# A change to a kernel

A Trainium2 kernel in raw Bass. Each change is traced through the code before it is run; then its result is given, and at the end why.

## The inputs

From the reference program:

~~~python
D_MODEL = 1024
BATCH = 1
SEQ = 256
DEPTH = 2
HEAD_DIM = 64
N_Q_A = 16
N_KV_A = 2
GROUP_A = N_Q_A // N_KV_A
WINDOW = 128
BLOCK = 128
N_H_B = 16
ROT_DIM = HEAD_DIM // 4
ROPE_THETA = 500000.0
D_FF = -(-8 * D_MODEL // (3 * 256)) * 256
N_MIXERS = 2
N_A = (DEPTH + 1) // 2
N_B = DEPTH // 2
QKV_A = (N_Q_A + 2 * N_KV_A) * HEAD_DIM
QKV_B = 3 * N_H_B * HEAD_DIM
EPS = 1e-6
DEPTH_2 = 1
D_MIX = D_MODEL
D_A = D_MIX // 2
D_B = D_MIX - D_A
N_HEADS_A = 8
HEAD_DIM_A = D_A // N_HEADS_A
N_GROUPS_B = 8
GROUP_DIM_B = D_B // N_GROUPS_B
CHUNK = 128
CONV_WIDTH = 31
D_IN = 2 * D_A + 2 * D_B
D_FF_2 = -(-8 * D_MODEL // (3 * 256)) * 256
N_MOD = 6
_drawn_inputs = setup_inputs
def setup_inputs(seed=0):
    out = dict(first_inputs(seed))
    for name, value in second_inputs(seed + 1).items():
        if name != "x":
            out[name + "_2"] = value
    return out
def setup_inputs(seed=0):
    import zlib
    import numpy as np
    out = dict(_drawn_inputs(seed))
    spreads = {}
    factors = {'ada_b': 3.793,
     'norm1_g': 4.121,
     'q_norm_a': 8.0,
     'k_norm_a': 8.0,
     'sinks_a': 6.178,
     'b_in_2': 6.057,
     'a_ln_g_2': 18.811,
     'a_ln_b_2': 43.473,
     'b_conv_b_2': 4.953,
     'b_gn_g_2': 7.866,
     'b_gn_b_2': 40.211,
     'out_norm_a_g_2': 3.547,
     'out_norm_b_g_2': 2.994,
     'a_spatial_b_2': 4.201,
     'norm2_g_2': 4.137,
     'ada_f_b_2': 2.717}
    for name, (base, spread) in spreads.items():
        noise = np.random.default_rng([zlib.crc32(name.encode()), seed]).standard_normal(out[name].shape)
        drawn = base * np.exp(spread * noise) if base else spread * noise
        out[name] = __import__('jax').numpy.asarray(drawn.astype(out[name].dtype))
    for name, factor in factors.items():
        out[name] = (out[name] * factor).astype(out[name].dtype)
    return out
~~~

## The kernel

This version passes the check below. Parts that the changes do not touch are left out, as marked.

~~~python
from contextlib import ExitStack
import numpy as np
import concourse.bass as bass
from concourse import mybir
F32 = mybir.dt.float32
F32R = mybir.dt.float32r
BF16 = mybir.dt.bfloat16
I32 = mybir.dt.int32
ALU = mybir.AluOpType
ACT = mybir.ActivationFunctionType
AX_X = mybir.AxisListType.X
P = 128
D = 1024
T = 256
KT = D // P
HD = 64
# ... lines 17 to 35 left out
    at, out = 0, {}
# ... lines 37 to 41 left out
U0 = starts(UNITS)
# ... lines 43 to 50 left out
MODS_BY_NORM = [4, 10, 16, 22, 28, 34, 40]
MODS_BY_OUT = [6, 18, 30]
MODS_BY_DOWN = [12, 24, 36]
# ... lines 54 to 59 stand in the diff
        ("norm1_g", 16), ("q_norm_a", 1), ("k_norm_a", 1), ("conv_rest", 4 * DVE_TAPS),
        ("gap2", P - 18 - 4 * DVE_TAPS), ("conv_sets", 16 * SETS)]
COL = starts(ROWS)
N_ROWS = sum(n for _, n in ROWS)
ROW_TILES = -(-N_ROWS // P)
# ... lines 65 to 85 left out
C_INVF, C_ROPE, C_KEEP, C_EPS, C_HALFPI, C_ONE = range(6)
# ... lines 87 to 99 left out
    for base in (0, HD):
# ... lines 101 to 124 left out
def build(nc, a, out):
    ctx = ExitStack()
    with ctx:
        def sb(name, shape, dt=F32, stack=ctx):
            return stack.enter_context(nc.sbuf_tensor(name, shape, dt))
        def ps(name, shape):
            return ctx.enter_context(nc.psum_tensor(name, shape, F32))
        def sem(name):
            return ctx.enter_context(nc.semaphore(name))
        RAW = sb("RAW", [P, 4, 2048])
        WH = sb("WH", [P, 4, 2048], F32R)
        WL = sb("WL", [P, 4, 2048], F32R)
        ADA = sb("ADA", [P, 2, 4, 512])
        ACC = sb("ACC", [P, 2, 512])
        X = sb("X", [P, KT, T])
        XH = sb("XH", [P, KT, T], F32R)
        XL = sb("XL", [P, KT, T], F32R)
# ... lines 142 to 157 left out
        s1 = ExitStack()
        with s1:
            VROWS = sb("VROWS", [P, ROW_TILES, P], F32, s1)
            CROWS = sb("CROWS", [2 * KT, P], F32, s1)
            CTMP = sb("CTMP", [P, T_W], F32, s1)
            POSI = sb("POSI", [P, T], I32, s1)
            ANG = sb("ANG", [P, 4, T], F32, s1)
            COS = sb("COS", [P, T], F32, s1)
            SIN = sb("SIN", [P, T], F32, s1)
            SINK = sb("SINK", [P, 2, 16], F32, s1)
            NSINK = sb("NSINK", [P, 2, 16], F32, s1)
            with ExitStack() as s0:
                ADA3 = sb("ADA3", [P, KT, 512], F32, s0)
            QA = sb("QA", [P, 9, T], F32, s1)
# ... lines 172 to 180 stand in the diff
            PT = sb("PT", [P, 2, 2, 384], F32, s1)
            SM = sb("SM", [P, 2, 6, 4], F32, s1)
            RS_SUM = sb("RS_SUM", [P, 2, 4], F32, s1)
        s2 = ExitStack()
        with s2:
# ... lines 186 to 192 left out
            OH = sb("OH", [P, KT // 2, T], F32R, s2)
            OL = sb("OL", [P, KT // 2, T], F32R, s2)
        s3 = ExitStack()
        with s3:
# ... lines 197 to 203 left out
            BSB = sb("BSB", [P, 4, P], F32, s3)
# ... lines 205 to 227 left out
        M = ps("M", [P, 8, T])
        AUX = ps("AUX", [P, 8, T])
        MB = M[:, :, :].rearrange("p (b h) t -> p b (h t)", h=2)
        AB4 = AUX[:, :, :].rearrange("p (b h) t -> p b (h t)", h=2)
        ADP = AUX[:, 6, 0:16]
# ... lines 233 to 238 stand in the diff
        YS_WIDTH = T + SPAN
        YS_NEAR = min(4096 // YS_WIDTH - 12, 4)
        def shifted(rows, r, j0, j1):
# ... lines 242 to 246 left out
        def tap_weights(j):
            if j < 2:
                rows = DG[:, j, :]
            elif j == 2:
# ... lines 251 to 259 left out
        def cc(i):
            return CONST[:, K0["cols"] + i:K0["cols"] + i + 1]
# ... lines 262 to 266 left out
        IDENT, BLK, ONES, TNEG, ONEG = (kc(n) for n in ("ident", "blk", "ones", "tneg", "oneg"))
        XTOK = TMP[:, :, :].rearrange("p (m a) t -> p m (a t)", m=2)
        landed = [sem(f"landed{i}") for i in range(4)]
        h_ready, l_ready, w_used, bank_done = sem("h_ready"), sem("l_ready"), sem("w_used"), sem("bank_done")
        a_landed = [sem(f"a_landed{i}") for i in range(2)]
        early_landed = [[sem(f"early_landed{i}_{h}") for h in range(2)] for i in range(len(EARLY))]
        a_rows, a_chain, acc_red, mod_ready, acc_turned, part_ready = (
            sem(n) for n in ("a_rows", "a_chain", "acc_red", "mod_ready", "acc_turned", "part_ready"))
        x_ready, sq_ready, sq_sum, ssq_ready, std_ready = (sem(n) for n in ("x_ready", "sq_ready", "sq_sum", "ssq_ready", "std_ready"))
        rstd_ready, rstd_spread, coef_ready, t_ready = (sem(n) for n in ("rstd_ready", "rstd_spread", "coef_ready", "t_ready"))
        hh_ready, xin_ready = sem("hh_ready"), sem("xin_ready")
        uh_ready, ul_ready, rb_ready, bi_ready, first_scaled = (sem(n) for n in ("uh_ready", "ul_ready", "rb_ready", "bi_ready", "first_scaled"))
        silu_ready, midf_ready, midh_ready, mid_ready = (sem(n) for n in ("silu_ready", "midf_ready", "midh_ready", "mid_ready"))
        kv_landed = [sem(f"kv_landed{h}") for h in range(2)]
        kv_high, kv_low_ready, xn_ready, xn_turned, xv_ready = (
            sem(n) for n in ("kv_high", "kv_low_ready", "xn_ready", "xn_turned", "xv_ready"))
        crows_in, const_in, rest_in, early_rows_in, late_rows_in, x_in, pos_in, misc_in = (
            sem(n) for n in ("crows_in", "const_in", "rest_in", "early_rows_in", "late_rows_in", "x_in", "pos_in", "misc_in"))
# ... lines 285 to 292 stand in the diff
            sem(n) for n in ("qb_ev", "sb_z", "sb_zp", "sb_az", "sb_ex", "sb_ln", "sb_sp", "sb_e", "sb_a", "sb_o"))
        mx_in, mx_tril, mx_wt_t, mx_wt, mx_pad, mx_sg, mx_y0, cv_c, dg_ready, ys_in, tap_done, ug_ready = (
            sem(n) for n in ("mx_in", "mx_tril", "mx_wt_t", "mx_wt", "mx_pad", "mx_sg", "mx_y0", "cv_c", "dg_ready", "ys_in", "tap_done", "ug_ready"))
        cent_ready, gn_copied = sem("cent_ready"), sem("gn_copied")
        v_x, v_g, v_mu, v_c, v_s2, v_sd, v_rs, v_n, v_b = (sem(n) for n in ("v_x", "v_g", "v_mu", "v_c", "v_s2", "v_sd", "v_rs", "v_n", "v_b"))
        gn_c, gn_sq, gn_var, gn_std, gn_rs, gn_spread, gn_n, yb_ready = (
            sem(n) for n in ("gn_c", "gn_sq", "gn_var", "gn_std", "gn_rs", "gn_spread", "gn_n", "yb_ready"))
        sp_done, ya_t, ya_ready = sem("sp_done"), sem("ya_t"), sem("ya_ready")
        on_sq, on_ssq, on_std, on_rs, on_spread, on_t = (sem(n) for n in ("on_sq", "on_ssq", "on_std", "on_rs", "on_spread", "on_t"))
        xo_ready, o_turned, o_copied, o_stored = (sem(n) for n in ("xo_ready", "o_turned", "o_copied", "o_stored"))
        row_out, row_in = sem("row_out"), sem("row_in")
# ... lines 304 to 312 left out
        qkv_a_src, wo_a_src = kp(a["wqkv_a"][0]), kp(a["wo_a"][0])
# ... lines 314 to 318 left out
        def slot(base, k):
            return (base + k) % 4
# ... lines 321 to 348 left out
        def _(sp):
# ... lines 350 to 362 left out
            def ada_block(b):
                ada_load(ada_src[b // 12], 512 * (b % 12), b)
# ... lines 365 to 369 left out
            def load_square(base, k, src, col, half=None):
                unit_free(base, k)
                s, t0 = slot(base, k), 4 * (k % 2 if half is None else half)
                for q in range(2):
                    sp.dma_start(RAW[:, s, 1024 * q:1024 * q + 1024].rearrange("p (t n) -> p t n", t=2),
                                 src[:, t0 + 2 * q:t0 + 2 * q + 2, col:col + 512]).then_inc(landed[s], 16)
# ... lines 376 to 433 left out
                sp.dma_start(RAW[:, 0, 1024 * q:1024 * q + 1024].rearrange("p (t n) -> p t n", t=4),
                             qkv_a_src[:, 4 * q:4 * q + 4, D:D + 256]).then_inc(kv_landed[q], 16)
            for k in range(3):
# ... lines 437 to 446 stand in the diff
                for k in range(2):
                    load_square(U0["qkv_b"], 2 * g + k, qkv_b_src, QKV_B_COLS[g])
                if g in (1, 4):
                    ada_block(QKV_B_BLOCKS[g // 3])
            for k in range(4):
                if k == 2:
                    ada_block(QKV_B_BLOCKS[2])
                load_square(U0["wo_b"], k, wo_b_src, 512 * (k % 2), k // 2)
            feed_forward(1)
            for g in range(4):
                for k in range(2):
                    load_square(U0["w_in"], 2 * g + k, in_src, IN_COLS[g])
# ... lines 459 to 469 left out
        def _(pool):
# ... lines 471 to 475 left out
            def square_sum(n):
# ... lines 477 to 479 left out
                pool.tensor_tensor(SQS[:, :], TMP[:, 0, :], TMP[:, 1, :], ALU.add).then_inc(sq_sum, 1)
                for j in range(2, 5):
# ... lines 482 to 487 stand in the diff
            pool.dma_start(WSP[:, :, :], a["a_spatial_w_2"][0].rearrange("h t s -> t h s")).then_inc(mx_in, 16)
            pool.dma_start(TRIL[:, :], a["tril"]).then_inc(mx_in, 16)
            for e in range(2):
                pool.dma_start(BSB[HD * e:HD * e + HD, :, :],
                               a["a_spatial_b_2"][0].rearrange("(j e) t -> e j t", e=2)[e].partition_broadcast(HD)).then_inc(mx_in, 16)
# ... lines 493 to 503 left out
        def _(act):
# ... lines 505 to 508 left out
            def high(base, k, i=0):
                s = slot(base, k)
                act.wait_ge(landed[s], landed_by(base, k, i))
                if base + k >= 4:
                    act.wait_ge(w_used, base + k - 3 + 4 * i)
                act.activation(WH[:, s, :], RAW[:, s, :], ACT.Copy).then_inc(h_ready, 1)
# ... lines 515 to 617 left out
            def kv_half(h, ready):
                act.wait_ge(kv_landed[h], 16)
                at = slice(1024 * h, 1024 * h + 1024)
                act.activation(WH[:, 0, at], RAW[:, 0, at], ACT.Copy).then_inc(ready, 1)
            for j in range(KT):
                act.wait_ge(xn_turned, j // 2 + 1)
                act.activation(TMP[:, j, :], XN[j], ACT.Copy).then_inc(t_ready, 1)
# ... lines 625 to 628 left out
            for j in range(KT):
                act.activation(XH[:, j, :], TMP[:, j, :], ACT.Identity, scale=COEF[:, j:j + 1], bias=mod(0, 0, j)).then_inc(hh_ready, 1)
# ... lines 631 to 633 left out
                high(U0["qkv_a"], k)
            def qa_take(i):
                if i == 0:
# ... lines 637 to 645 stand in the diff
                rows = QA[:, 8, :] if i == 0 else QN[:, i % 4, :]
                gain = vc("k_norm_a" if i == 0 else "q_norm_a", 0)
                act.activation(rows, M[:, QA_PRODUCT[i], :], ACT.Copy, scale=gain).then_inc(qa_gain, 1)
# ... lines 649 to 655 stand in the diff
            qa_roots(0)
            act.wait_ge(v_turned, 1)
            act.activation(VA[:, :, :], M[:, 1, :].rearrange("p (m d) -> p m d", m=2), ACT.Copy).then_inc(va_ready, 1)
            act.wait_ge(rows_turned, 2)
            columns(LATE_ROWS)
            high(U0["qkv_a"], 4)
            act.wait_ge(ks_t, 1)
            act.activation(KS[:, :], AUX[:, 4, :], ACT.Copy).then_inc(ks_ready, 1)
# ... lines 664 to 674 stand in the diff
                    act.wait_ge(sa_tr, 2 * (b - 1))
# ... lines 676 to 682 stand in the diff
                act.wait_ge(sa_d, b + 1)
                act.activation(SM[:, b % 2, 3, :], SM[:, b % 2, 2, :], ACT.Exp).then_inc(sa_e, 1)
# ... lines 685 to 705 stand in the diff
                if g % 3 < 2:
                    dst, at = (QB, KB)[g % 3], 4 * (g // 3)
                    for n in range(4):
                        if g == 0:
                            act.wait_ge(bi_ready, 4)
                            act.wait_ge(first_scaled, 5 + n)
                            act.activation(QB[:, n, :], QB[:, n, :], ACT.Identity, scale=SCALE, bias=BI[:, n:n + 1]).then_inc(qb_ev, 1)
                            continue
                        wait_tile("qkv_b", g, n, base + 2 * g + 1)
                        act.activation(dst[:, at + n, :], M[:, 4 * (g % 2) + n, :], ACT.Copy,
                                       scale=SCALE if g % 3 == 0 else 1.0).then_inc(qb_ev, 1)
                else:
                    for m in range(2):
                        if m == 0:
                            act.wait_ge(bank_done, BD["qkv_b"] + g + 1)
                        else:
                            act.wait_ge(w_used, base + 2 * g + 2)
# ... lines 723 to 848 left out
        def _(dve):
            GAINS = [("norm1_g", 0), ("norm2_g", 0), ("norm1_g", 8), ("norm2_g", 8), ("norm1_g_2", 0),
                     ("norm2_g_2", 0), ("norm_f_g", 0)]
            def low(base, k, i=0):
                s = slot(base, k)
                dve.wait_ge(h_ready, base + k + 1 + 4 * i)
                dve.tensor_tensor(WL[:, s, :], RAW[:, s, :], WH[:, s, :], ALU.subtract).then_inc(l_ready, 1)
# ... lines 856 to 880 left out
            def ada_turn(b):
                turned = ACC[:, b % 2, :]
                if b >= 2:
                    dve.wait_ge(part_ready, b - 1)
                dve.wait_ge(a_rows, 2 * b + 2)
                dve.transpose(turned, SUMS).then_inc(acc_turned, 1)
                dve.wait_ge(acc_turned, b + 1)
                dve.tensor_copy(PART[:, part_at(b):part_at(b) + 16], turned.rearrange("p (x r) -> p x r", r=32)[:, :, 0]).then_inc(part_ready, 1)
            def fold_bias(f):
                b, n = FOLDS[f][0], len(FOLDS[f])
                if f == 0:
                    dve.wait_ge(vc_ready, len(EARLY_ROWS))
                dve.wait_ge(acc_red, f + 1)
                at = slice(4 * b, 4 * b + 4 * n)
                dve.tensor_tensor(MOD[:, at], ADP[:, 0:4 * n], VC[:, at], ALU.add).then_inc(mod_ready, n)
# ... lines 896 to 938 left out
            def late_norm(n, base, between=lambda: None):
                fill = 3 * (n // 2) + 2 * (n % 2)
# ... lines 941 to 1112 left out
            def qa_recip(g):
                n = len(QA_GROUPS[g])
                dve.wait_ge(qa_std, g + 1)
                dve.reciprocal(QRS[:, g, 0:4 * n], QSTD[:, g, 0:4 * n]).then_inc(qa_rs, 1)
# ... lines 1117 to 1119 left out
            def qa_rope(i):
                if i == 0:
                    dve.wait_ge(qa_n, 1)
                else:
                    dve.wait_ge(qa_gain, i + 1)
                dve.tensor_tensor(QA[:, QA_ROWS[i], :], QN[:, i % 4, :], COS[:, :], ALU.mult).then_inc(qa_c, 1)
                if i >= 2:
                    dve.wait_ge(qa_q, i - 1)
                dve.stream_shuffle(QT2[:, i % 2, :], QN[:, i % 4, :], HALVES_SWAPPED).then_inc(qa_sh, 1)
                dve.wait_ge(qa_sh, i + 1)
                dve.tensor_tensor(QT2[:, i % 2, :], QT2[:, i % 2, :], SIN[:, :], ALU.mult).then_inc(qa_t2, 1)
            def qa_add(i):
                dve.wait_ge(qa_t2, i + 1)
                dve.tensor_tensor(QA[:, QA_ROWS[i], :], QA[:, QA_ROWS[i], :], QT2[:, i % 2, :], ALU.add).then_inc(qa_q, 1)
            def qa_group(g):
                for i in QA_GROUPS[g]:
                    qa_rope(i)
                    qa_add(i)
# ... lines 1138 to 1140 left out
            dve.tensor_scalar(NSINK[:, :, :], SINK[:, :, :], -1.0, None, ALU.mult).then_inc(sink_ready, 1)
            dve.wait_ge(trig_ready, 1)
            qa_recip(0)
# ... lines 1144 to 1153 stand in the diff
            def sa_max(b):
                p = b % 2
# ... lines 1156 to 1164 stand in the diff
                    dve.wait_ge(sa_e, b - 1)
                nsink = NSINK[:, :, 2 * b:2 * b + 2].rearrange("p k e -> p e k")
                sink = SINK[:, :, 2 * b:2 * b + 2].rearrange("p k e -> p e k")
                def small(row):
                    return SM[:, p, row, :].rearrange("p (e k) -> p e k", k=2)
                if b in (0, 4):
                    dve.wait_ge(qa_rs, 2 + b // 4)
                dve.tensor_tensor(small(0), small(0), query_roots(b), ALU.mult).then_inc(sa_mr, 1)
                dve.wait_ge(sa_mr, b + 1)
                dve.scalar_tensor_tensor(out=small(1), in0=small(0), scalar=-1.0, in1=nsink,
                                         op0=ALU.mult, op1=ALU.min).then_inc(sa_nm, 1)
                dve.wait_ge(sa_nm, b + 1)
                dve.tensor_tensor(small(2), sink, small(1), ALU.add).then_inc(sa_d, 1)
            def sa_divide(b):
                p = b % 2
                dve.wait_ge(sa_p, 4 * b + 4)
                dve.wait_ge(sa_e, b + 1)
                dve.tensor_tensor(SM[:, p, 4, :], RS_SUM[:, p, :], SM[:, p, 3, :], ALU.add).then_inc(sa_t, 1)
                dve.wait_ge(sa_t, b + 1)
                dve.reciprocal(SM[:, p, 5, :], SM[:, p, 4, :]).then_inc(sa_r, 1)
                dve.wait_ge(sa_r, b + 1)
                for e in range(2):
                    for blk, lo, hi in ((0, 0, P), (1, P, 3 * P)):
                        dve.tensor_scalar(PR[:, p, e, lo:hi], PR[:, p, e, lo:hi], SM[:, p, 5, 2 * e + blk:2 * e + blk + 1], None,
                                          ALU.mult).then_inc(sa_pn, 1)
            def attn_low(fill, b):
                dve.wait_ge(hh_ready, KT * fill + b + 1)
                o = AUX[:, 4, :] if fill == 1 else AUX[:, 0, :]
                high_, low_ = (OH, OL) if fill == 4 and b < 4 else (XH, XL)
# ... lines 1194 to 1224 stand in the diff
                z = AB4[:, 1 + h % 2, 0:384]
                dve.wait_ge(sb_z, h + 1)
                if h >= 3:
# ... lines 1228 to 1354 left out
            for j in range(4):
                dve.wait_ge(sp_done, j // 2 + 1)
                bias = BSB[:, j, :].unsqueeze(1).to_broadcast([P, 2, P])
# ... lines 1358 to 1420 left out
        def _(pe):
            def three(out_ap, wh, wl, xh, xl, start, stop):
                pe.matmul(out_ap, wh, xh, start=start, stop=False, skip_group_check=True)
                pe.matmul(out_ap, wh, xl, start=False, stop=False, skip_group_check=True)
                return pe.matmul(out_ap, wl, xh, start=False, stop=stop, skip_group_check=True)
            def unit(base, k, i, taus, kts, x_of, first, last, by_rows=None, between=None):
                s = slot(base, k)
                pe.wait_ge(l_ready, base + k + 1 + 4 * i)
                width = 2048 // len(kts)
                if by_rows is not None and not last:
                    for q, kt in enumerate(kts):
                        xh, xl = x_of(kt)
                        pe.wait_ge(hh_ready, KT * by_rows + kt + 1)
                        for n, (tau, col) in enumerate(taus):
                            cols = slice(q * width + col, q * width + col + P)
                            pe.matmul(M[:, tau, :], WH[:, s, cols], xh, start=first and q == 0 and tau % 2 == 0, stop=False,
                                      skip_group_check=True)
                            pe.matmul(M[:, tau, :], WL[:, s, cols], xh, start=False, stop=False, skip_group_check=True)
                        pe.wait_ge(xin_ready, KT * by_rows + kt + 1)
                        for n, (tau, col) in enumerate(taus):
                            cols = slice(q * width + col, q * width + col + P)
                            mm = pe.matmul(M[:, tau, :], WH[:, s, cols], xl, start=False, stop=False, skip_group_check=True)
                    mm.then_inc(w_used, 1)
                    return
                pairs = [(q, n) for n in range(len(taus)) for q in range(len(kts))]
                if by_rows is not None:
                    pairs = [(q, n) for q in range(len(kts)) for n in range(len(taus))]
                for at, (q, n) in enumerate(pairs):
                    if by_rows is not None and n == 0:
                        pe.wait_ge(xin_ready, KT * by_rows + kts[q] + 1)
                    tau, col = taus[n]
                    xh, xl = x_of(kts[q])
                    cols = slice(q * width + col, q * width + col + P)
                    ends = last and q == len(kts) - 1
                    mm = three(M[:, tau, :], WH[:, s, cols], WL[:, s, cols], xh, xl,
                               first and q == 0 and tau % 2 == 0, ends)
                    if at == len(pairs) - 1:
                        mm.then_inc(w_used, 1)
                    elif ends and tau % 2 == 1:
                        mm.then_inc(bank_done, 1)
                    if between is not None and q == len(kts) - 1 and n < len(taus) - 1:
                        between[n]()
            def operand(kt):
                return XH[:, kt, :], XL[:, kt, :]
            def group(base, g, st, i=0, fill=None):
                taus = [(4 * st + n, n * P) for n in range(4)]
                unit(base, 2 * g, i, taus, range(0, 4), operand, True, False, fill)
                unit(base, 2 * g + 1, i, taus, range(4, 8), operand, False, True, fill)
            def first_group(base, n):
                for kt in range(KT):
# ... lines 1471 to 1476 left out
                    for m in range(4):
                        cols = slice(kt % 4 * 512 + m * P, kt % 4 * 512 + m * P + P)
# ... lines 1479 to 1481 left out
                    for m in range(4):
                        cols = slice(kt % 4 * 512 + m * P, kt % 4 * 512 + m * P + P)
# ... lines 1484 to 1509 left out
            def fold_reduce(f):
                n = len(FOLDS[f])
                pe.wait_ge(part_ready, FOLDS[f][-1] + 1)
                if f > 0:
                    pe.wait_ge(mod_ready, FOLDS[f][0])
                at = part_at(FOLDS[f][0])
                parts = PART[:, at:at + 16 * n].rearrange("p (x r) -> p r x", r=4)
                for r in range(4):
                    mm = pe.matmul(ADP[32 * r:32 * r + 32, 0:4 * n], kc("sel", 32), parts[:, r, :], start=True, stop=True)
                mm.then_inc(acc_red, 1)
            def ada_rows(b, h):
# ... lines 1521 to 1529 left out
                for kt in range(4 * h, 4 * h + 4):
                    c = slice(32 * (kt % 4), 32 * (kt % 4) + 32)
                    mm = pe.matmul(SUMS[c, :], COND[:, kt:kt + 1].to_broadcast([P, 32]), w[:, kt, :], start=h == 0, stop=h == 1,
                                   skip_group_check=True)
                mm.then_inc(a_rows, 1)
            def ada_block(b):
                for h in range(2):
                    ada_rows(b, h)
# ... lines 1538 to 1551 left out
            def token_means(sums, squares, columns, first, last):
                n = columns.shape[1]
                for m in range(2):
                    mm = pe.matmul(sums[:, n * m:n * m + n], squares[:, m * P:(m + 1) * P], columns,
                                   start=first and m == 0, stop=last, skip_group_check=True)
                return mm
# ... lines 1558 to 1593 left out
            def down_unit(base, k, x_of, order, set0_free, first, ending, i=0):
                s = slot(base, k)
                pe.wait_ge(l_ready, base + k + 1 + 4 * i)
                for at, n in enumerate(order):
                    if set0_free is not None and n == 0:
                        pe.wait_ge(midf_ready, set0_free)
                    for q in range(2):
                        xh, xl = x_of(2 * k + q)
                        cols = slice(q * D + n * P, q * D + n * P + P)
# ... lines 1603 to 1628 left out
            for m in range(2):
                pe.wait_ge(xn_ready, m + 1)
                for j in range(KT):
                    mm = pe.transpose(XN[j][:, m * P:(m + 1) * P], XN_TOK[m][:, j * P:(j + 1) * P], IDENT)
# ... lines 1633 to 1635 left out
            ada_block(3)
            fold_reduce(0)
            base = U0["qkv_a"]
# ... lines 1639 to 1650 stand in the diff
                    mm = spread(M[HD * e:HD * e + HD, 2, :], QRS[:, 0, :], e, 2)
                mm.then_inc(qa_spread, 1)
            def swap_keys():
                pe.wait_ge(qa_q, 1)
                pe.matmul(AUX[:, 4, :], CTMP[:, T0["swap"]:T0["swap"] + P], QA[:, 8, :], start=True, stop=True).then_inc(ks_t, 1)
            pe.wait_ge(kv_low_ready, 1)
            for kt in range(KT):
                if kt == KT // 2:
                    pe.wait_ge(l_ready, 1)
                pe.wait_ge(xin_ready, kt + 1)
                cols = slice(kt * 256, kt * 256 + P)
                three(M[:, 0, :], WH[:, 0, cols], WL[:, 0, cols], *operand(kt), kt == 0, kt == KT - 1)
                cols = slice(kt * 256 + P, kt * 256 + 2 * P)
                mm = three(M[:, 1, :], WH[:, 0, cols], WL[:, 0, cols], *operand(kt), False, kt == KT - 1)
            mm.then_inc(w_used, 1)
            pe.wait_ge(misc_in, 48)
            sets = [[(4 + n, n * P) for n in range(4)], [(n, n * P) for n in range(4)]]
            unit(base, 1, 0, sets[0], range(0, 4), operand, True, False)
            pe.wait_ge(rest_in, 16)
            qa_mean(0)
            pe.wait_ge(late_rows_in, 16 * row_dmas(LATE_ROWS))
            pe.wait_ge(v_turn, 1)
            for m in range(2):
                mm = pe.transpose(M[:, 1, m * P:(m + 1) * P], VTURN[:, m * P:(m + 1) * P], IDENT)
            mm.then_inc(v_turned, 1)
            pe.wait_ge(vc_ready, len(EARLY_ROWS))
            turn_rows(LATE_ROWS)
            unit(base, 2, 0, sets[0], range(4, 8), operand, False, True,
                 between=[spread_key_roots, lambda: None, lambda: None])
            ada_block(4)
# ... lines 1681 to 1698 stand in the diff
                    pe.matmul(bank[:, P:3 * P], QA[rows, b, P:2 * P], keys, start=False, stop=False, skip_group_check=True)
# ... lines 1700 to 1718 stand in the diff
                    pe.matmul(outs[e][:, 0:P], VA[:, 0, kv], PT[:, b % 2, e, 0:P], start=True, stop=True, skip_group_check=True)
                for e in range(2):
                    pe.matmul(outs[e][:, P:2 * P], VA[:, 0, kv], PT[:, b % 2, e, P:2 * P], start=True, stop=False, skip_group_check=True)
                for e in range(2):
# ... lines 1723 to 1750 stand in the diff
                if t >= 1:
                    pe.wait_ge(sb_a, 2 * t)
                heads_ = [(AB4[:, 1 + e, :], slice(HD * e, HD * e + HD)) for e in range(2)]
                for bank, rows in heads_:
                    pe.matmul(bank[:, 0:2 * P], KB[rows, t, 0:P], QB[rows, t, :], start=True, stop=False, skip_group_check=True)
                for bank, rows in heads_:
                    pe.matmul(bank[:, 2 * P:3 * P], KB[rows, t, P:2 * P], QB[rows, t, P:2 * P], start=False, stop=False, skip_group_check=True)
                for bank, rows in heads_:
                    pe.matmul(bank[:, 0:P], IDB[:, :], MASKB[:, :], start=False, stop=False, skip_group_check=True)
                    pe.matmul(bank[:, 2 * P:3 * P], IDB[:, :], MASKB[:, :], start=False, stop=True, skip_group_check=True).then_inc(sb_z, 1)
            def sb_logs(h):
# ... lines 1762 to 1765 left out
                pe.matmul(bank[:, 2 * P:3 * P], TNEG, sp_[:, 2 * P:3 * P], start=False, stop=True, skip_group_check=True).then_inc(sb_e, 1)
# ... lines 1767 to 1778 left out
            def tiles_of(k, st, kts, tile, first, last):
# ... lines 1780 to 1782 left out
                for q, kt in enumerate(kts):
                    xh, xl = operand(kt)
                    cols = slice(q * 512 + tile * P, q * 512 + tile * P + P)
# ... lines 1786 to 1791 left out
            def rows_of(k, st, q, kt, first, last):
# ... lines 1793 to 1797 left out
                for n in range(4):
                    cols = slice(q * 512 + n * P, q * 512 + n * P + P)
# ... lines 1800 to 1837 left out
            outs = [(MB[:, m, :], True) for m in range(2)]
# ... lines 1839 to 1853 left out
            for t in range(8):
                fill = project if t < 4 else out_rows
# ... lines 1856 to 1884 left out
            outs = [(MB[:, m, :], True) for m in range(2)]
# ... lines 1886 to 1950 left out
            sets = [[(n, n * P) for n in range(4)], [(4 + n, n * P) for n in range(4)]]
# ... lines 1952 to 1995 left out
~~~

## The check

Each version is built for the chip and then run in the instruction-level simulator with its race detector on. The run must end, and the outputs must be finite and agree with the reference within bounds. A version can fail by a data race, a semaphore race, a deadlock, NaN or inf, wrong values, a read of memory that it has not written, or a refusal by the build. The simulator fills memory that was never written with NaN and refuses most reads of bytes that still belong to an earlier tile.

## Change 1, to the kernel above

~~~diff
--- before.py
+++ after.py
@@ -54,6 +54,7 @@
 QA_GROUPS = [[0], [1, 2, 3, 4], [5, 6, 7, 8]]
 QA_ROWS = [8, 0, 1, 2, 3, 4, 5, 6, 7]
 QA_PRODUCT = [0, 4, 5, 6, 7, 0, 1, 2, 3]
+ADA_TURNS = {0: 5, 2: 6, 3: 7, 5: 8}
 ROWS = [("ada_b", 96), ("ada_b_2", 48), ("ada_f_b", 16), ("norm2_g", 16), ("norm1_g_2", 8),
         ("norm2_g_2", 8), ("norm_f_g", 8), ("b_in_2", 16), ("b_conv_b_2", 4), ("b_gn_g_2", 4),
         ("b_gn_b_2", 4), ("out_norm_a_g_2", 4), ("out_norm_b_g_2", 4), ("gap", 20),
@@ -172,9 +173,10 @@
             KS = sb("KS", [P, T], F32, s1)
             VTURN = sb("VTURN", [P, T], F32, s1)
             VA = sb("VA", [P, 2, P], F32, s1)
-            QSQ = sb("QSQ", [P, 2, T], F32, s1)
+            QSQ = sb("QSQ", [P, 4, T], F32, s1)
             QSTD = sb("QSTD", [P, 3, 16], F32, s1)
             QRS = sb("QRS", [P, 3, 16], F32, s1)
+            HALF_ROOT = sb("HALF_ROOT", [P, 16], F32, s1)
             QN = sb("QN", [P, 4, T], F32, s1)
             QT2 = sb("QT2", [P, 2, T], F32, s1)
             PR = sb("PR", [P, 2, 2, 384], F32, s1)
@@ -233,6 +235,9 @@
         SUMS = AB4[:, 3, :]
         FIRST = [AB4[:, 1, 0:T + 2], AB4[:, 2, 0:T + 2], MB[:, 0, 0:T + 2], MB[:, 1, 0:T + 2]]
         FIRST_BIAS = [AB4[:, 1:3, T], MB[:, 0:2, T]]
+        QA_SUMS = [AUX[:, 5, P + 16 * g:P + 16 * g + 16] for g in range(3)]
+        SCORES = [AB4[:, 0, :], MB[:, 2, :], MB[:, 3, :]]
+        TURNED_P = AB4[:, 1, 0:3 * P]
         ON_SUMS = [AUX[:, 5, 32:34], AUX[:, 1, 0:2]]
         ON_SPREAD = [AUX[:, 4, :], AUX[:, 0, :]]
         GN_SPREAD = [AUX[:, q, :] for q in (6, 7, 4, 5)]
@@ -285,8 +290,8 @@
         c_turned, cond_ready, rows_turned, vc_ready, x_turned = (sem(n) for n in ("c_turned", "cond_ready", "rows_turned", "vc_ready", "x_turned"))
         masks_ready, ang_v, ang_s, trig_ready, sink_ready, gain_ready = (
             sem(n) for n in ("masks_ready", "ang_v", "ang_s", "trig_ready", "sink_ready", "gain_ready"))
-        qa_sq, qa_gain, qa_ssq, qa_std, qa_rs, qa_spread, qa_n, qa_sh, qa_c, qa_t2, qa_q, ks_t, ks_ready, v_turn, v_turned, va_ready = (
-            sem(n) for n in ("qa_sq", "qa_gain", "qa_ssq", "qa_std", "qa_rs", "qa_spread", "qa_n", "qa_sh", "qa_c", "qa_t2", "qa_q", "ks_t", "ks_ready", "v_turn", "v_turned", "va_ready"))
+        qa_sq, qa_gain, qa_ssq, qa_std, qa_rs, qa_spread, qa_n, qa_sh, qa_c, qa_t2, qa_q, ks_t, ks_ready, v_turn, v_turned, va_ready, half_in = (
+            sem(n) for n in ("qa_sq", "qa_gain", "qa_ssq", "qa_std", "qa_rs", "qa_spread", "qa_n", "qa_sh", "qa_c", "qa_t2", "qa_q", "ks_t", "ks_ready", "v_turn", "v_turned", "va_ready", "half_in"))
         sa_s, sa_m, sa_mr, sa_nm, sa_d, sa_p, sa_e, sa_t, sa_r, sa_pn, sa_tr, sa_ptc, sa_o = (
             sem(n) for n in ("sa_s", "sa_m", "sa_mr", "sa_nm", "sa_d", "sa_p", "sa_e", "sa_t", "sa_r", "sa_pn", "sa_tr", "sa_ptc", "sa_o"))
         qb_ev, sb_z, sb_zp, sb_az, sb_ex, sb_ln, sb_sp, sb_e, sb_a, sb_o = (
@@ -437,10 +442,11 @@
                 load_square(U0["qkv_a"], 1 + k, qkv_a_src, 512 * (k // 2), k % 2)
             ada_block(4)
             load_square(U0["qkv_a"], 4, qkv_a_src, 512, 1)
-            for k in range(4):
+            load_square(U0["wo_a"], 0, wo_a_src, 0)
+            for k in range(1, 4):
                 load_square(U0["wo_a"], k, wo_a_src, 512 * (k // 2))
-                ada_block(5 + k)
-            for b in range(9, 11):
+                ada_block(4 + k)
+            for b in range(8, 11):
                 ada_block(b)
             feed_forward(0)
             for g in range(6):
@@ -482,6 +488,9 @@
                     pool.wait_ge(sq_ready, KT * n + j + 1)
                     pool.wait_ge(sq_sum, 4 * (n - 1) + j - 1)
                     pool.tensor_tensor(SQS[:, :], SQS[:, :], TMP[:, j, :], ALU.add).then_inc(sq_sum, 1)
+            pool.wait_ge(half_in, 1)
+            pool.wait_ge(qa_std, 3)
+            pool.tensor_tensor(QRS[:, 2, :], QSTD[:, 2, :], HALF_ROOT[:, :], ALU.pow).then_inc(qa_rs, 1)
             for n in range(1, 5):
                 square_sum(n)
             pool.wait_ge(w_used, U0["w_in"])
@@ -637,9 +646,9 @@
                     act.wait_ge(w_used, 1)
                 else:
                     wait_tile("qkv_a", (i - 1) // 4, (i - 1) % 4, 2 * ((i - 1) // 4) + 2)
-                if i >= 2:
-                    act.wait_ge(qa_ssq, i - 1)
-                act.activation(QSQ[:, i % 2, :], M[:, QA_PRODUCT[i], :], ACT.Square).then_inc(qa_sq, 1)
+                if i >= 4:
+                    act.wait_ge(qa_ssq, i - 3)
+                act.activation(QSQ[:, i % 4, :], M[:, QA_PRODUCT[i], :], ACT.Square).then_inc(qa_sq, 1)
                 if i >= 4:
                     act.wait_ge(qa_c, i - 3)
                     act.wait_ge(qa_sh, i - 3)
@@ -649,7 +658,7 @@
             def qa_roots(g):
                 n = len(QA_GROUPS[g])
                 act.wait_ge(qa_ssq, QA_GROUPS[g][-1] + 1)
-                act.activation(QSTD[:, g, 0:4 * n], AUX[:, 2 * (g % 2), 0:4 * n], ACT.Sqrt, bias=cc(C_EPS)).then_inc(qa_std, 1)
+                act.activation(QSTD[:, g, 0:4 * n], QA_SUMS[g][:, 0:4 * n], ACT.Sqrt if g < 2 else ACT.Identity, bias=cc(C_EPS)).then_inc(qa_std, 1)
             act.wait_ge(gain_ready, 1)
             qa_take(0)
             act.activation(VTURN[:, :], M[:, 1, :], ACT.Copy).then_inc(v_turn, 1)
@@ -664,11 +673,8 @@
             for i in range(1, 5):
                 qa_take(i)
             qa_roots(1)
+            act.preload_act_table(ACT.Exp)
             high(U0["wo_a"], 0)
-            for i in range(5, 9):
-                qa_take(i)
-            qa_roots(2)
-            act.preload_act_table(ACT.Exp)
             def sa_exp(b):
                 act.wait_ge(sa_nm, b + 1)
                 if b >= 2:
@@ -676,7 +682,7 @@
                 for e in range(2):
                     for blk, lo, hi in ((0, 0, P), (1, P, 3 * P)):
                         root = 4 * (b % 4) + 2 * blk + e
-                        act.activation(PR[:, b % 2, e, lo:hi], MB[:, 2 - 2 * (b % 2) + e, lo:hi], ACT.Exp,
+                        act.activation(PR[:, b % 2, e, lo:hi], SCORES[(2 * b + e) % 3][:, lo:hi], ACT.Exp,
                                        scale=QRS[:, 1 + b // 4, root:root + 1],
                                        bias=SM[:, b % 2, 1, 2 * e + blk:2 * e + blk + 1],
                                        accum_out=RS_SUM[:, b % 2, 2 * e + blk:2 * e + blk + 1]).then_inc(sa_p, 1)
@@ -685,21 +691,32 @@
             def attn_high(b):
                 act.wait_ge(sa_o, b + 1)
                 act.activation(XH[:, b, :], AUX[:, 4, :], ACT.Copy).then_inc(hh_ready, 1)
+            def turned_copy(b, e):
+                act.wait_ge(sa_tr, 2 * b + e + 1)
+                if b >= 2:
+                    act.wait_ge(sa_o, b - 1)
+                act.activation(PT[:, b % 2, e, :], TURNED_P, ACT.Copy).then_inc(sa_ptc, 1)
             sa_exp(0)
+            high(U0["wo_a"], 1)
             sa_exp(1)
             for b in range(8):
-                for e in range(2):
-                    act.wait_ge(sa_tr, 2 * b + e + 1)
-                    if b >= 2:
-                        act.wait_ge(sa_o, b - 1)
-                    act.activation(PT[:, b % 2, e, :], AB4[:, e, 0:384], ACT.Copy).then_inc(sa_ptc, 1)
+                turned_copy(b, 0)
                 if b > 0:
                     attn_high(b - 1)
+                else:
+                    qa_take(5)
+                    qa_take(6)
+                turned_copy(b, 1)
                 if b + 2 < 8:
                     sa_exp(b + 2)
+                else:
+                    high(U0["wo_a"], b - 4)
+                if b == 0:
+                    qa_take(7)
+                    qa_take(8)
+                elif b == 1:
+                    qa_roots(2)
             attn_high(7)
-            for k in range(1, 4):
-                high(U0["wo_a"], k)
             feed_forward(0)
             base = U0["qkv_b"]
             def qb_copy(g):
@@ -1144,10 +1161,9 @@
             qa_keys()
             qa_group(0)
             low(base, 4)
+            dve.memset(HALF_ROOT[:, :], -0.5).then_inc(half_in, 1)
             ada_turn(4)
             qa_group(1)
-            ada_turn(5)
-            low(U0["wo_a"], 0)
             def query_roots(b):
                 at = 4 * (b % 4)
                 return QRS[:, 1 + b // 4, at:at + 4].rearrange("p (k e) -> p e k", e=2)
@@ -1156,9 +1172,10 @@
                 if b >= 2:
                     dve.wait_ge(sa_r, b - 1)
                 dve.wait_ge(sa_s, b + 1)
-                for blk, lo, hi in ((0, 0, P), (1, P, 3 * P)):
-                    dve.reduce_max(SM[:, p, 0, blk:4:2], MB[:, 2 - 2 * p:4 - 2 * p, lo:hi], AX_X).then_inc(sa_m, 1)
-                dve.wait_ge(sa_m, 2 * b + 2)
+                for e in range(2):
+                    for blk, lo, hi in ((0, 0, P), (1, P, 3 * P)):
+                        dve.reduce_max(SM[:, p, 0, 2 * e + blk:2 * e + blk + 1], SCORES[(2 * b + e) % 3][:, lo:hi], AX_X).then_inc(sa_m, 1)
+                dve.wait_ge(sa_m, 4 * b + 4)
                 if b == 0:
                     dve.wait_ge(sink_ready, 1)
                 if b >= 2:
@@ -1194,31 +1211,35 @@
                 dve.tensor_tensor(low_[:, b, :], o, high_[:, b, :], ALU.subtract).then_inc(xin_ready, 1)
             qa_recip(1)
             sa_max(0)
-            qa_group(2)
-            ada_turn(6)
+            low(U0["wo_a"], 0)
+            sa_max(1)
             sa_divide(0)
-            sa_max(1)
-            ada_turn(7)
+            low(U0["wo_a"], 1)
             for b in range(8):
                 if b + 1 < 8:
                     sa_divide(b + 1)
-                if b == 1:
-                    qa_recip(2)
+                if b < 2:
+                    for i in range(5 + 2 * b, 7 + 2 * b):
+                        qa_rope(i)
+                        qa_add(i)
                 if b + 2 < 8:
                     sa_max(b + 2)
                 if b > 0:
                     attn_low(1, b - 1)
-                if b in (0, 4):
-                    fold_bias(1 + b // 4)
-                elif b in (1, 3, 5):
-                    ada_turn(8 + b // 2)
+                if b in ADA_TURNS:
+                    ada_turn(ADA_TURNS[b])
+                elif b == 4:
+                    fold_bias(1)
+                if b >= 6:
+                    low(U0["wo_a"], b - 4)
             attn_low(1, 7)
-            for k in range(1, 4):
-                low(U0["wo_a"], k)
+            ada_turn(9)
             add_out("wo_a", 0, 0)
+            fold_bias(2)
             def before_ffn_a():
                 coefficients(1)
                 add_out("wo_a", 0, 1)
+                ada_turn(10)
             feed_forward(0, before_ffn_a)
             base = U0["qkv_b"]
             def sb_abs(h):
@@ -1639,12 +1660,8 @@
             def qa_mean(i):
                 g, first = [(g, t[0]) for g, t in enumerate(QA_GROUPS) if i in t][0]
                 pe.wait_ge(qa_sq, i + 1)
-                if i == first and g == 1:
-                    pe.wait_ge(vc_ready, ROW_TILES)
-                if i == first and g == 2:
-                    pe.wait_ge(qa_std, 1)
                 at = 4 * (i - first)
-                token_means(AUX[:, 2 * (g % 2), at:at + 4], QSQ[:, i % 2, :], BLK[:, 0:P:HD], i == first, True).then_inc(qa_ssq, 1)
+                token_means(QA_SUMS[g][:, at:at + 4], QSQ[:, i % 4, :], BLK[:, 0:P:HD], True, True).then_inc(qa_ssq, 1)
             def spread_key_roots():
                 pe.wait_ge(qa_rs, 1)
                 for e in range(2):
@@ -1681,18 +1698,42 @@
             pe.wait_ge(qa_gain, 1)
             pe.wait_ge(va_ready, 1)
             swap_keys()
-            unit(base, 3, 0, sets[1], range(0, 4), operand, True, False,
-                 between=[lambda: None, lambda: [qa_mean(i) for i in range(1, 5)], lambda: None])
-            ada_block(5)
-            unit(base, 4, 0, sets[1], range(4, 8), operand, False, True)
+            def query_tile(c):
+                k, n = 3 + c // 4, c % 4
+                s = slot(base, k)
+                if n == 0:
+                    pe.wait_ge(l_ready, base + k + 1)
+                for q in range(4):
+                    cols = slice(q * 512 + n * P, q * 512 + n * P + P)
+                    mm = three(M[:, n, :], WH[:, s, cols], WL[:, s, cols], *operand(4 * (k - 3) + q),
+                               k == 3 and q == 0 and n % 2 == 0, k == 4 and q == 3)
+                if n == 3:
+                    mm.then_inc(w_used, 1)
+                elif k == 4 and n == 1:
+                    mm.then_inc(bank_done, 1)
+            def out_row(kt):
+                k, q = kt // 4, kt % 4
+                s = slot(U0["wo_a"], k)
+                if kt == 0:
+                    pe.wait_ge(qa_gain, 9)
+                if q == 0:
+                    pe.wait_ge(l_ready, U0["wo_a"] + k + 1)
+                pe.wait_ge(xin_ready, KT + kt + 1)
+                for n in range(4):
+                    cols = slice(q * 512 + n * P, q * 512 + n * P + P)
+                    mm = three(M[:, n, :], WH[:, s, cols], WL[:, s, cols], *operand(kt), kt == 0 and n % 2 == 0, kt == KT - 1)
+                    if kt == KT - 1 and n == 1:
+                        mm.then_inc(bank_done, 1)
+                if q == 3:
+                    mm.then_inc(w_used, 1)
             def sa_scores(b):
                 pair = []
-                if b >= 2:
-                    pe.wait_ge(sa_p, 4 * b - 4)
+                if b >= 1:
+                    pe.wait_ge(sa_p, 4 * b - 2)
                 for e in range(2):
                     rows = slice(HD * e, HD * e + HD)
                     keys = QA[rows, 8, :] if e == b // 4 else KS[rows, :]
-                    pair.append((MB[:, 2 - 2 * (b % 2) + e, :], rows, keys))
+                    pair.append((SCORES[(2 * b + e) % 3], rows, keys))
                 for bank, rows, keys in pair:
                     pe.matmul(bank[:, 0:P], QA[rows, b, 0:P], keys[:, 0:P], start=True, stop=False, skip_group_check=True)
                 for bank, rows, keys in pair:
@@ -1700,19 +1741,22 @@
                 for bank, rows, keys in pair:
                     mm = pe.matmul(bank[:, 0:3 * P], IDB[:, :], MASKA[:, :], start=False, stop=True, skip_group_check=True)
                 mm.then_inc(sa_s, 1)
-            def sa_turn(b):
-                for e in range(2):
-                    pe.wait_ge(sa_pn, 4 * b + 2 * e + 2)
-                    if b >= 1:
-                        pe.wait_ge(sa_ptc, 2 * (b - 1) + e + 1)
-                    for blk in range(3):
-                        cols = slice(blk * P, blk * P + P)
-                        mm = pe.transpose(AB4[:, e, cols], PR[:, b % 2, e, cols], IDENT)
-                    mm.then_inc(sa_tr, 1)
+            def sa_turn(b, e):
+                pe.wait_ge(sa_pn, 4 * b + 2 * e + 2)
+                if b == 0 and e == 0:
+                    pe.wait_ge(vc_ready, ROW_TILES)
+                else:
+                    pe.wait_ge(sa_ptc, 2 * b + e)
+                for blk in range(3):
+                    cols = slice(blk * P, blk * P + P)
+                    mm = pe.transpose(TURNED_P[:, cols], PR[:, b % 2, e, cols], IDENT)
+                mm.then_inc(sa_tr, 1)
             def sa_rows(b):
                 kv = slice(HD * (b // 4), HD * (b // 4) + HD)
                 if b >= 1:
                     pe.wait_ge(xin_ready, KT + b)
+                if b < 2:
+                    pe.wait_ge(qa_std, 2 + b)
                 pe.wait_ge(sa_ptc, 2 * b + 2)
                 outs = [AUX[HD * e:HD * e + HD, 4, :] for e in range(2)]
                 for e in range(2):
@@ -1723,28 +1767,53 @@
                     mm = pe.matmul(outs[e][:, P:2 * P], VA[:, 1, kv], PT[:, b % 2, e, 2 * P:3 * P], start=False, stop=True,
                                    skip_group_check=True)
                 mm.then_inc(sa_o, 1)
-            ada_block(6)
+            query_tile(0)
+            query_tile(1)
+            pe.wait_ge(ks_ready, 1)
+            for i in range(1, 5):
+                qa_mean(i)
+            query_tile(2)
             pe.wait_ge(masks_ready, 3)
+            pe.wait_ge(qa_gain, 3)
+            pe.wait_ge(qa_q, 2)
+            sa_scores(0)
+            query_tile(3)
+            query_tile(4)
+            pe.wait_ge(qa_gain, 5)
             pe.wait_ge(qa_q, 5)
-            sa_scores(0)
-            for i in range(5, 9):
-                qa_mean(i)
-            pe.wait_ge(qa_q, 9)
             sa_scores(1)
-            ada_block(7)
+            query_tile(5)
             for b in range(8):
+                if b == 2:
+                    pe.wait_ge(xin_ready, KT + 1)
+                    for i in range(5, 9):
+                        qa_mean(i)
+                    pe.wait_ge(qa_q, 9)
                 if b + 2 < 8:
                     sa_scores(b + 2)
-                sa_turn(b)
+                sa_turn(b, 0)
+                if b == 0:
+                    query_tile(6)
+                    query_tile(7)
+                elif b >= 3:
+                    out_row(b - 3)
+                sa_turn(b, 1)
                 if b > 0:
                     sa_rows(b - 1)
-                if b in (0, 4):
-                    fold_reduce(1 + b // 4)
-                elif b in (1, 3, 5):
-                    ada_block(8 + b // 2)
+                if b in ADA_TURNS:
+                    ada_block(ADA_TURNS[b])
+                elif b == 4:
+                    fold_reduce(1)
+            out_row(5)
             sa_rows(7)
-            group(U0["wo_a"], 0, 0, 0, 1)
-            group(U0["wo_a"], 1, 1)
+            out_row(6)
+            ada_block(9)
+            out_row(7)
+            last_tiles = [(4 + n, n * P) for n in range(4)]
+            unit(U0["wo_a"], 2, 0, last_tiles, range(0, 4), operand, True, False)
+            fold_reduce(2)
+            unit(U0["wo_a"], 3, 0, last_tiles, range(4, 8), operand, False, True)
+            ada_block(10)
             feed_forward(0)
             base = U0["qkv_b"]
             def sb_scores(t):
~~~

### Trace

1. Hunks in order.
 - `ADA_TURNS`: maps loop trips to ada blocks.
 - Buffers: `QSQ` doubles to 4 slots, `HALF_ROOT` [P,16] is new.
 - PSUM views: `QA_SUMS` (AUX 5, bank AB4[2]), `SCORES` (AB4[0], MB[2], MB[3]), `TURNED_P` (AB4[1]).
 - Semaphore `half_in`.
 - SP: wo_a loads precede their ada blocks by one.
 - Pool: a `pow` making `QRS[:,2]`, raising `qa_rs`.
 - ACT: `qa_take` ring of 4, `qa_roots(2)` through Identity, takes 5 to 8 and wo_a `high` calls spread into the attention loop.
 - DVE: memset, per-bank maxima, ropes 5 to 8, lows and ada turns rescheduled.
 - PE: `query_tile`, `out_row`, split `sa_turn`, new waits and order.

2. Space and layout. Growth is 2048 + 64 bytes a partition; the total cannot be formed from the printed lines. Does the larger QSQ disturb the reuse of ADA3? ADA3 is 8·512·4 = 16384 bytes; if the allocator stacks, QA 9216 + KS, VTURN, VA 3072 + QSQ 4096 = 16384, so QSQ ends where ADA3 did. `act.wait_ge(w_used, 1)` in take 0 also puts the first QSQ write behind PE's completed unit 0, and matmuls complete in order.

3. QSQ and QN rings. Take 4 writes QSQ slot 0 after `qa_ssq` 1 (mean 0). Take 5 needs 2, take 8 needs 5, reached by mean 4. None needs means 5 to 8, which PE issues only at b=2. QN slots: take 8 needs `qa_c` and `qa_sh` 5, met by rope 4. Both rings hold.

4. QA_SUMS in AB4[2], shared with AUX[4]. Does a mean collide with a reader there? `pe.wait_ge(ks_ready, 1)` precedes means 1 to 4, so ACT's KS copy is over. Means 5 to 8 follow `xin_ready` KT+1, so `attn_high(0)` and `attn_low(1,0)` have read AUX[4]. `sa_rows(0)` waits `qa_std` 2 and `sa_rows(1)` waits 3, after the root reads. Every mean now passes `first=True`: m=0 clears the bank's bits, m=1 overwrites two other columns. The PSUM page of the Trainium skill says clearing touches bits and not data, so earlier sums stay; no AUX[4] accumulation is open then. Columns end at 256+128+48 = 432 of 512.

5. SCORES ring. b=0 uses 0,1; b=1 uses 2,0; b=2 uses 1,2; b=7 uses 2,0. Trip b must find chunk 2b−2, that is (b−1, e=0), consumed: `sa_p` 4(b−1)+2 = 4b−2, as coded. For b=1 that is 2, for b=2 it is 6, for b=7 it is 26. Exp follows `sa_nm`, so the DVE maxima are past as well. Banks MB[2] and MB[3] held products 1 to 4: `qa_gain` 3 covers M[4], M[5]; `qa_gain` 5 covers M[6], M[7]. `qa_q` 2 and 5 cover the query rows, `qa_q` 9 rows 4 to 7.

6. The maxima. `SM[..., 2*e+blk]` matches the old `blk:4:2`; four increments a trip meet `4*b+4`. Operands are [P,1] outputs in SBUF with one PSUM input, legal on VectorE.

7. TURNED_P, single buffer. The first turn waits `vc_ready` ROW_TILES, the wait formerly guarding this bank in the group 1 mean. Later turns wait `sa_ptc` 2b+e: (0,1) needs 1, (1,0) needs 2, (7,1) needs 15. Copies into PT wait `sa_o` b−1, as before.

8. `query_tile`. Tiles 0 and 2 start MB[0] and MB[1]; 1 and 3 find clear bits and overwrite; tiles 4 to 7 accumulate with no other start in those banks. `w_used` rises at c=3 and c=7, `bank_done` at c=5, the same totals as the unit calls. ACT may read MB[0] for takes 5 and 6 while tiles 6 and 7 write MB[1], a different bank. XH row 0 is overwritten by `attn_high(0)` only after `sa_o` 1, behind tile 7 on PE.

9. `out_row`. `qa_gain` 9 frees M[0..3]. Row 0 sits at b=3 and needs `xin_ready` KT+1; row 4 at b=7 needs KT+5, raised by DVE in trip 5. Starts fall at kt=0 for n=0,2 only. `w_used` rises after rows 3 and 7, `bank_done` at row 7, n=1. Slots: wo_a units 5 to 8 use 1,2,3,0 and `high` waits `w_used` 2,3,4,5, all reachable where placed. The final unit writes MB[2], MB[3] after `sa_pn` implied every exp.

10. Deadlock over the first trips? PE scores(1) need `sa_p` 2 from `sa_exp(0)`, needing `sa_max(0)` on DVE: available. PE b=0 needs `sa_pn` 2 from `sa_divide(0)`, then tiles 6, 7. ACT takes 5, 6 need tile 5, already issued. DVE ropes 5, 6 follow, then `sa_max(2)`, then `sa_exp(2)`, then takes 7, 8 with `w_used` 5. At b=1, `attn_high(0)` needs `sa_o` 1; PE's `sa_rows(0)` follows turn (1,1), needing only `sa_ptc` 3. ACT's `qa_roots(2)` waits means 5 to 8 at PE b=2, which need `attn_low(1,0)` and no later ACT work. Last: rows(7) need KT+7 from `attn_high(6)`, issued after rows(6). No cycle.

11. `qa_rs` has two incrementing engines. Can Pool supply the count 2? Pool waits `qa_std` 3, which follows `sa_exp(0)`, which follows `sa_nm` 1, which follows DVE's wait for `qa_rs` 2. Pool's is therefore always the third, and `sa_max(4)` waits 3. Exp(4) sees QRS through `sa_nm`. Pool's operands are SBUF: QSTD after `qa_std`, all 16 columns written, and HALF_ROOT after `half_in`. Mean plus eps to −0.5 equals the old root and reciprocal. The Trainium skill does not say whether Pool takes `pow`.

12. ACT tables. Exp is preloaded earlier; between come only Square, Copy, Identity. The ScalarE page puts copy and identity among the fillers of every set, and the compiler inserts loads for others.

13. Ada blocks and folds. PE order is 5,6,7, fold 1, 8, 9, fold 2, 10; DVE's is identical. The old order had the same folds between the same blocks, so `part_ready` and `mod_ready` chains keep their sequence. `fold_reduce(2)` waits on `ada_turn(9)`, issued after `attn_low(1,7)`. `add_out("wo_a",0,0)` depends on row 7, earlier on PE. SP loads of ada 6 to 10 each wait on blocks PE reaches before the dependent weights. The bodies of `ada_load`, `add_out` and FOLDS are left out.

14. Forecast: no fault found. The riskiest access is the mean for groups 1 and 2 in the attention output bank, closed by `pe.wait_ge(ks_ready, 1)`, `pe.wait_ge(xin_ready, KT + 1)` and `pe.wait_ge(qa_std, 2 + b)`. Residual doubt lies in Pool's `pow` and the unseen space total. The version should pass.

Verdict before the run: it passes the check (chance of passing: 83 in 100).

### Result

The version passed the check. It also gave the right result on a Trainium2 chip.

## Why change 1 passed

A near version failed with a data race:

~~~text
PsumBankConflict: PSUM bank conflict (core 0): Activation READ(AUX) and the earlier PE WRITE(AUX) both use PSUM bank 6, partitions 0-31, and nothing orders them: the earlier instruction is PE instruction #396 and engine Activation is only synchronized with PE instructions through #388.
Prior Instruction I-5472 :  PE Matmult out=[dt.float32@AUX_set+1454:[[2048, 128], [1, 2]]] in=[dt.float32@CONST_set+296:[[680, 128], [64, 2]], dt.float32@QSQ_set+128:[[1024, 128], [1, 128]]] start_tensor_calc=False stop_tensor_calc=True tile_size=(128, 128) tile_position=(0, 0)  update:S[qa_ssq]++1
[cut]
~~~

From that version to this one (the hunks that bear on the fault; 4 others are left out):

~~~diff
--- before.py
+++ after.py
@@ -237,7 +237,6 @@
         FIRST_BIAS = [AB4[:, 1:3, T], MB[:, 0:2, T]]
         QA_SUMS = [AUX[:, 5, P + 16 * g:P + 16 * g + 16] for g in range(3)]
-        SCORES = [AB4[:, 0:2, :], MB[:, 2:4, :]]
-        HEADS_OUT = [rows[:, :, 3 * P:4 * P] for rows in SCORES]
-        TURNED_P = AB4[:, 2, 0:3 * P]
+        SCORES = [AB4[:, 0, :], MB[:, 2, :], MB[:, 3, :]]
+        TURNED_P = AB4[:, 1, 0:3 * P]
         ON_SUMS = [AUX[:, 5, 32:34], AUX[:, 1, 0:2]]
         ON_SPREAD = [AUX[:, 4, :], AUX[:, 0, :]]
@@ -692,5 +691,5 @@
             def attn_high(b):
                 act.wait_ge(sa_o, b + 1)
-                act.activation(XH[:, b, :].rearrange("p (c t) -> p c t", c=2), HEADS_OUT[b % 2], ACT.Copy).then_inc(hh_ready, 1)
+                act.activation(XH[:, b, :], AUX[:, 4, :], ACT.Copy).then_inc(hh_ready, 1)
             def turned_copy(b, e):
                 act.wait_ge(sa_tr, 2 * b + e + 1)
@@ -1207,9 +1207,7 @@
             def attn_low(fill, b):
                 dve.wait_ge(hh_ready, KT * fill + b + 1)
-                if fill == 1:
-                    o, high_, low_ = HEADS_OUT[b % 2], *(x[:, b, :].rearrange("p (c t) -> p c t", c=2) for x in (XH, XL))
-                else:
-                    o, high_, low_ = AUX[:, 0, :], *(x[:, b, :] for x in ((OH, OL) if b < 4 else (XH, XL)))
-                dve.tensor_tensor(low_, o, high_, ALU.subtract).then_inc(xin_ready, 1)
+                o = AUX[:, 4, :] if fill == 1 else AUX[:, 0, :]
+                high_, low_ = (OH, OL) if fill == 4 and b < 4 else (XH, XL)
+                dve.tensor_tensor(low_[:, b, :], o, high_[:, b, :], ALU.subtract).then_inc(xin_ready, 1)
             qa_recip(1)
             sa_max(0)
@@ -1757,33 +1754,37 @@
             def sa_rows(b):
                 kv = slice(HD * (b // 4), HD * (b // 4) + HD)
-                if b >= 2:
-                    pe.wait_ge(xin_ready, KT + b - 1)
+                if b >= 1:
+                    pe.wait_ge(xin_ready, KT + b)
+                if b < 2:
+                    pe.wait_ge(qa_std, 2 + b)
                 pe.wait_ge(sa_ptc, 2 * b + 2)
-                outs = [HEADS_OUT[b % 2][HD * e:HD * e + HD, :, :] for e in range(2)]
+                outs = [AUX[HD * e:HD * e + HD, 4, :] for e in range(2)]
                 for e in range(2):
-                    pe.matmul(outs[e][:, 0, :], VA[:, 0, kv], PT[:, b % 2, e, 0:P], start=True, stop=True, skip_group_check=True)
+                    pe.matmul(outs[e][:, 0:P], VA[:, 0, kv], PT[:, b % 2, e, 0:P], start=True, stop=True, skip_group_check=True)
                 for e in range(2):
-                    pe.matmul(outs[e][:, 1, :], VA[:, 0, kv], PT[:, b % 2, e, P:2 * P], start=True, stop=False, skip_group_check=True)
+                    pe.matmul(outs[e][:, P:2 * P], VA[:, 0, kv], PT[:, b % 2, e, P:2 * P], start=True, stop=False, skip_group_check=True)
                 for e in range(2):
-                    mm = pe.matmul(outs[e][:, 1, :], VA[:, 1, kv], PT[:, b % 2, e, 2 * P:3 * P], start=False, stop=True,
+                    mm = pe.matmul(outs[e][:, P:2 * P], VA[:, 1, kv], PT[:, b % 2, e, 2 * P:3 * P], start=False, stop=True,
                                    skip_group_check=True)
                 mm.then_inc(sa_o, 1)
             query_tile(0)
             query_tile(1)
+            pe.wait_ge(ks_ready, 1)
             for i in range(1, 5):
                 qa_mean(i)
             query_tile(2)
             pe.wait_ge(masks_ready, 3)
-            pe.wait_ge(vc_ready, ROW_TILES)
+            pe.wait_ge(qa_gain, 3)
             pe.wait_ge(qa_q, 2)
             sa_scores(0)
             query_tile(3)
+            query_tile(4)
             pe.wait_ge(qa_gain, 5)
             pe.wait_ge(qa_q, 5)
             sa_scores(1)
-            query_tile(4)
             query_tile(5)
             for b in range(8):
                 if b == 2:
+                    pe.wait_ge(xin_ready, KT + 1)
                     for i in range(5, 9):
                         qa_mean(i)
~~~

The riskiest place is AUX bank `AB4[2]`. It holds all three `QA_SUMS` and `AUX[:, 4, :]`, the output of `sa_rows`. Before PE writes means 5 to 8 at b=2, `pe.wait_ge(xin_ready, KT + 1)` waits for `attn_low(1, 0)`, which itself follows `attn_high(0)`, so both readers of that output are done. `sa_rows(1)` then waits for `qa_std` 3, so ACT has read the sums before PE writes the bank again.

The near version had `TURNED_P = AB4[:, 2, 0:3 * P]` in that bank. The message's write at `AUX_set+1454` is 5·256 + 128 + 32 + 12 + 2: group 2, mean 8, second half. Eight mean matmuls end at #396, so #388 is the last one of `sa_rows(0)`, for which `attn_high(0)` waits. ACT's next read is likely `turned_copy(1, 1)`; the message does not name it. It waited for `sa_tr` 4, and nothing made PE wait for that copy before the means.

Here `TURNED_P = AB4[:, 1, 0:3 * P]` keeps that copy in another bank. The PSUM page of the Trainium skill gives the rule: two engines may not touch one bank and quadrant at once, whatever the columns. The message reports a breach of it.

The trace in hindsight. The forecast was right. Step 4 decided it: it found the bank shared by the sums and the attention output, and closed it with `ks_ready`, `xin_ready` KT+1 and the two `qa_std` waits.

Two statements in step 10 are false. "needing only `sa_ptc` 3": turn (1,1) also waits for `sa_pn` 4+2+2 = 8, from `sa_divide(1)`. "need KT+7 from `attn_high(6)`": `attn_high` raises `hh_ready`; KT+7 of `xin_ready` comes from `attn_low(1, 6)`. Neither makes a cycle.

Steps 8, 10 and 13 lean on left-out lines: `wait_tile`, FOLDS, and `ada_load`. The pass settles Pool's `pow`, the space total and the absence of a deadlock.

To carry over. When small sums move into a PSUM bank that other results use, list every engine's reads of that whole bank and find, for each, the wait that holds back the next PE write, even where the columns are disjoint.
